# A change to a kernel

A Trainium2 kernel in raw Bass. Each change is traced through the code before it is run; then its result is given, and at the end why.

## The inputs

From the reference program:

~~~python
D_MODEL = 1024
BATCH = 1
SEQ = 512
DEPTH = 1
HEAD_DIM = 128
MIX_WIDTH = D_MODEL
GDN_WIDTH = MIX_WIDTH // 2
RET_WIDTH = MIX_WIDTH - GDN_WIDTH
GDN_HEADS = GDN_WIDTH // HEAD_DIM
RET_HEADS = RET_WIDTH // HEAD_DIM
SHORT_CONV = 4
FFN_CONV = 3
D_FF = ((8 * D_MODEL // 3 + 255) // 256) * 256
CHUNK = 64
RET_ROPE_BASE = 10000.0
EPS = 1e-6
IN_SPLITS = (GDN_WIDTH, GDN_WIDTH, GDN_WIDTH, GDN_WIDTH, GDN_HEADS, GDN_HEADS,
             RET_WIDTH, RET_WIDTH, RET_WIDTH, RET_WIDTH)
IN_COLS = 4 * GDN_WIDTH + 2 * GDN_HEADS + 4 * RET_WIDTH
DEPTH_2 = 2
N_ATTN_HEADS = 8
HEAD_DIM_2 = D_MODEL // 16
ATTN_DIM = N_ATTN_HEADS * HEAD_DIM_2
Q_BLOCK = 128
FORGET_BIAS_MEAN = 3.0
POOL_WINDOWS = (2, 4, 8, 16)
N_POOL_GROUPS = len(POOL_WINDOWS)
POOL_GROUP_DIM = D_MODEL // 8
POOL_DIM = N_POOL_GROUPS * POOL_GROUP_DIM
EVEN_IN_DIM = 3 * ATTN_DIM + N_ATTN_HEADS + POOL_DIM
EVEN_MIX_DIM = ATTN_DIM + POOL_DIM
CONV_DIM = D_MODEL
CONV_WIDTH = 31
D_FF_2 = 2816
def setup_inputs(seed=0):
    out = dict(first_inputs(seed))
    for name, value in second_inputs(seed + 1).items():
        if name != "x":
            out[name + "_2"] = value
    return out
def setup_inputs(seed=0):
    import zlib
    import numpy as np
    out = dict(_drawn_inputs(seed))
    spreads = {}
    factors = {'gdn_norm_w': 5.494,
     'mlp_norm_w': 3.598,
     'even_q_norm_g_2': 5.637,
     'even_k_norm_g_2': 4.501,
     'odd_dw_b_2': 3.266,
     'odd_ln_b_2': 6.625,
     'ffn_conv_b_2': 3.185}
    for name, (base, spread) in spreads.items():
        noise = np.random.default_rng([zlib.crc32(name.encode()), seed]).standard_normal(out[name].shape)
        drawn = base * np.exp(spread * noise) if base else spread * noise
        out[name] = __import__('jax').numpy.asarray(drawn.astype(out[name].dtype))
    for name, factor in factors.items():
        out[name] = (out[name] * factor).astype(out[name].dtype)
    return out
~~~

## The kernel

This version passes the check below. Parts that the changes do not touch are left out, as marked.

~~~python
from collections import namedtuple
from contextlib import ExitStack
import numpy as np
import concourse.bass as bass
from concourse import mybir
F32 = mybir.dt.float32
F32R = mybir.dt.float32r
ALU = mybir.AluOpType
ACT = mybir.ActivationFunctionType
AX = mybir.AxisListType.X
P = 128
S = 512
D = 1024
DK = D // P
TB = S // P
F_FF = 2816
FC = F_FF // P
HEADS = 4
AH, AD = 8, 64
TAPS_GDN, TAPS_FF, TAPS_DW = 4, 3, 31
WINDOWS = (2, 4, 8, 16)
EPS = 1e-6
PACKED = 5
SHIFTED = S + 4 * (PACKED - 1)
SHIFT_LOADS = 16
LAG, KEPT = 3, 4
BLK = DK * P
# ... lines 28 to 34 stand in the diff
            ln_g=DK, ln_b=DK, dw_b=DK, pool_scale=len(WINDOWS), gdn_norm=1, q_norm=1, k_norm=1,
            a_log=1, ab_bias=1, b_f=1, gdn_conv=12 * TAPS_GDN, mlp_conv=2 * FC * TAPS_FF,
            ffn_conv0=2 * FC * TAPS_FF, ffn_conv1=2 * FC * TAPS_FF, ffn_bias0=2 * FC, ffn_bias1=2 * FC,
            dw=DK * TAPS_DW)
COL_AT, _at = {}, 0
for _n, _w in COLS.items():
# ... lines 41 to 67 left out
    def give(self, sem):
        self.made[sem] = self.made.get(sem, 0) + 1
        self.newest = sem
        return sem
# ... lines 72 to 83 left out
COMMON = 3 * DK * S + RAWS * BLK + 2 * RING * BLK + NCOLS + SMALL + 4 * S + DK + TB + 1
ARENA = 212800 // 4 - COMMON - 24
SEMS = """cols_ready cols_rest consts_ready mix_ready mask_ready decay_ready even_ready out_stored
 hi_ready lo_ready block_done evac eps_ready vec_step act_step
 nh_ready sq_ready nl_ready acc_done stat_done root_done rcol_done rcol_ready wfe_ready
 sqb_ready accb_done second_sum both_roots
 tap_done conv_done silu_done glu_done ah_ready al_ready
# ... lines 91 to 98 stand in the diff
 att_done att_hi att_low
 sigmoid_done conf_glu taps_done taps_used pivot_done pivot_ready
 u_chunks u_square u_squared ln_sums ln_done delta_square delta_ready variance rstd_ready ln_scaled ln_silu ln_hi ln_low""".split()
def allocate(nc, ctx):
    def sb(name, shape, dt=F32):
        return ctx.enter_context(nc.sbuf_tensor(name, shape, dt))
    consts = sb("consts", [P, SMALL])
    return names(
        res=sb("res", [P, DK, S]), nh=sb("nh", [P, DK, S], F32R), nl=sb("nl", [P, DK, S], F32R),
        raw=sb("raw", [P, RAWS, BLK]), wh=sb("wh", [P, RING, BLK], F32R), wl=sb("wl", [P, RING, BLK], F32R),
        cols=sb("cols", [P, NCOLS]), consts=consts, ones=consts[:, 0:P], ident=consts[:, P:2 * P],
        acc=sb("acc", [P, S]), r=sb("r", [P, S]), sq=sb("sq", [P, 2, S]), wfe=sb("wfe", [P, DK]), rcol=sb("rcol", [P, TB]),
        eps=sb("eps", [P, 1]),
        bank=[ctx.enter_context(nc.psum_tensor(f"bank{i}", [P, S], F32)) for i in range(8)],
        raw_ready=[ctx.enter_context(nc.semaphore(f"raw_ready{i}")) for i in range(RAWS)],
        packed=[ctx.enter_context(nc.semaphore(f"packed{i}")) for i in range(KEPT)],
        shifted=[ctx.enter_context(nc.semaphore(f"shifted{i}")) for i in range(KEPT)],
        x_ready=[ctx.enter_context(nc.semaphore(f"x_ready{i}")) for i in range(DK)],
        **{s: ctx.enter_context(nc.semaphore(s)) for s in SEMS})
def col(c, name, k=0, parts=P):
    at = COL_AT[name] + k
    return c.cols[0:parts, at:at + 1]
def odd_blocks(t, lv):
    return t.rearrange("p (b two w) -> p b two w", two=2, w=1 << lv)[:, :, 1, :]
def heads_view(t):
    return t.rearrange("p (h n) -> p h n", h=HEADS)
def tensor_program(c, m1, ff, m2, cf, e):
    n = Counts()
    bank = c.bank
    held = {}
    at = dict(piece=0, group=0)
    def mm(out, lhsT, rhs, start, stop):
        return e.matmul(out, lhsT, rhs, start=start, stop=stop, skip_group_check=True)
    def split_product(out, wh, wl, xh, xl, start, stop):
        mm(out, wh, xh, start, False)
        mm(out, wh, xl, False, False)
        return mm(out, wl, xh, False, stop)
    def take(j):
        if j in held:
            e.wait_ge(c.evac, held[j] + 1)
        held[j] = at["group"]
        at["group"] += 1
# ... lines 141 to 144 left out
    def piece(j, xh, xl, ks, first=True, last=True, ready=None, base=0):
        g = at["piece"]
        at["piece"] += 1
        e.wait_ge(c.lo_ready, g + 1)
        for i, k in enumerate(ks):
            if ready is not None:
                e.wait_ge(ready, base + k + 1)
            done = split_product(bank[j][:, :], c.wh[:, g % RING, i * P:(i + 1) * P], c.wl[:, g % RING, i * P:(i + 1) * P],
                                 xh[:, k, :], xl[:, k, :], first and i == 0, last and i == len(ks) - 1)
        done.then_inc(n.give(c.block_done), 1)
    def first_pair():
        at["piece"] += 2
        for j, k in [(0, 0), (0, 1), (1, 0), (1, 1)] + [(j, k) for k in range(2, DK) for j in range(2)]:
            if k == 0:
                e.wait_ge(c.lo_ready, j + 1)
            if j == 0 or k == 0:
                e.wait_ge(c.nl_ready, k + 1)
            done = split_product(bank[j][:, :], c.wh[:, j, k * P:(k + 1) * P], c.wl[:, j, k * P:(k + 1) * P],
                                 c.nh[:, k, :], c.nl[:, k, :], k == 0, k == DK - 1)
            if k == DK - 1:
                done.then_inc(n.give(c.block_done), 1)
    def token_pieces(ready=None, base=0, between=None, fn=None):
        for w in range(RING):
            g = at["piece"]
            at["piece"] += 1
            e.wait_ge(c.lo_ready, g + 1)
            if ready is not None:
                e.wait_ge(ready, base + 2 * w + 2)
            for t in range(TB):
                if w == 0:
                    take(t)
                for k in (2 * w, 2 * w + 1):
                    ts, ws = slice(t * P, (t + 1) * P), slice((k % 2) * S, (k % 2 + 1) * S)
                    done = split_product(bank[t][:, :], c.nh[:, k, ts], c.nl[:, k, ts],
                                         c.wh[:, g % RING, ws], c.wl[:, g % RING, ws], k == 0, k == DK - 1)
            done.then_inc(n.give(c.block_done), 1)
            for i in (between or {}).get(w, ()):
                fn(i)
    def token_sums(i, j=7):
        vacate(j)
        e.wait_ge(c.acc_done, (DK - 1) * (i + 1))
        mm(bank[j][:, :], c.ones[:, :], c.acc[:, :], True, True).then_inc(n.give(c.stat_done), 1)
    def root_columns(j):
        for t in range(TB):
            done = mm(bank[j][:, t:t + 1], c.r[0:8, t * P:(t + 1) * P], c.ident[0:8, 0:1], True, True)
        done.then_inc(n.give(c.rcol_done), 1)
    def feed_forward(i):
# ... lines 192 to 198 left out
        for m in range(DK):
            j = (2 * FC + m) % 6
            take(j)
            k0 = 0
# ... lines 203 to 208 left out
        piece(j, yh, yl, range(HEADS), ready=ready, base=base)
# ... lines 210 to 239 left out
    def head_sum(i):
# ... lines 241 to 243 left out
        mm(bank[m1.sum_bank[i % 6]][:, :], c.ones[:, :], m1.hsq[i], True, True).then_inc(n.give(c.head_summed), 1)
    for i in range(12):
# ... lines 246 to 258 left out
        if i == 1:
            vacate(6)
            e.wait_ge(c.decay_rows, 1)
            for t in range(TB):
                done = e.transpose(bank[6][:, t * 64:(t + 1) * 64], m1.rows[0:64, t * P:(t + 1) * P], c.ident[0:64, 0:64])
            done.then_inc(n.give(c.gcols_done), 1)
        if i == 2:
            for h in (0, 1):
                if h == 1:
                    e.wait_ge(c.gcols_ready, 1)
                mm(bank[7 - h % 2][:, :], m1.select[0:64, h * P:(h + 1) * P], m1.rows[0:64, :], True, True).then_inc(n.give(c.spread), 1)
        if i == 4:
            for h in (2, 3):
                e.wait_ge(c.spread_used, h - 1)
                mm(bank[7 - h % 2][:, :], m1.select[0:64, h * P:(h + 1) * P], m1.rows[0:64, :], True, True).then_inc(n.give(c.spread), 1)
# ... lines 274 to 284 left out
    hs = [slice(h * P, (h + 1) * P) for h in range(HEADS)]
    def four(j, fn):
        for h in range(HEADS):
            done = fn(h, bank[j][:, hs[h]])
        return done
    def chunk_bank(t, g):
        i = 4 * t + g
# ... lines 292 to 298 stand in the diff
            t, cs = i - 1, slice((i - 1) * P, i * P)
            if t == 0:
                e.wait_ge(c.head_logged, 12)
                e.wait_ge(c.head_scaled, 12)
            four(chunk_bank(t, 0), lambda h, o: e.transpose(o, m1.gk[:, h, cs], c.ident[:, :])).then_inc(n.give(c.chunk_ready), 1)
            four(chunk_bank(t, 1), lambda h, o: mm(o, m1.gk[:, h, cs], m1.gk[:, h, cs], True, True)).then_inc(n.give(c.chunk_ready), 1)
            four(chunk_bank(t, 2), lambda h, o: mm(o, m1.gk[:, h, cs], m1.gq[:, h, cs], True, True)).then_inc(n.give(c.chunk_ready), 1)
# ... lines 306 to 356 stand in the diff
        e.wait_ge(c.o_squared, t + 1)
        if t >= 1:
            e.wait_ge(c.o_logged, t)
        mm(bank[7][:, :], c.ones[:, :], m1.osq, True, True).then_inc(n.give(c.o_summed), 1)
    e.wait_ge(c.nw_ready, TB - 1)
    for t in range(TB):
        if t > 0:
            e.wait_ge(c.state_ready, t)
        for h in range(HEADS):
            o = bank[2][:, hs[h]]
            done = mm(o, m1.U[:, t, hs[h]], m1.vb[:, t, hs[h]], True, t == 0)
            if t > 0:
                done = mm(o, m1.nw[t][:, hs[h]], m1.state[t % 2][:, hs[h]], False, True)
        done.then_inc(n.give(c.u_done), 1)
        down_slices(t % 2, m1.yrh, m1.yrl)
        e.wait_ge(c.u_ready, t + 1)
        if t < TB - 1:
            four(3, lambda h, o: mm(o, m1.kd[:, t, hs[h]], m1.u[:, hs[h]], True, True)).then_inc(n.give(c.ds_done), 1)
        if t >= 2:
            e.wait_ge(c.o_used, t - 1)
        for h in range(HEADS):
            o = bank[4 + t % 2][:, hs[h]]
            if t > 0:
                mm(o, m1.state[t % 2][:, hs[h]], m1.qd[:, h, t * P:(t + 1) * P], True, False)
            done = mm(o, m1.u[:, hs[h]], m1.qk[:, t, hs[h]], t == 0, True)
        done.then_inc(n.give(c.o_done), 1)
        if t >= 1:
            chunk_sum(t - 1)
    down_slices(0, m1.yrh, m1.yrl)
    chunk_sum(TB - 1)
    down_slices(1, m1.yrh, m1.yrl)
    down_slices(0, m1.yrh, m1.yrl)
# ... lines 389 to 392 left out
    small = dict(read=None)
    def small_product(lhsT, rhs, done, read, j=7):
        if j == 7:
            e.wait_ge(*small["read"])
# ... lines 397 to 399 left out
        mm(bank[j][:, :], lhsT, rhs, True, True).then_inc(n.give(done), 1)
# ... lines 401 to 409 left out
    def second_sum(w):
        if w == 1:
# ... lines 412 to 414 left out
            mm(bank[6][:, :], c.ones[:, :], m2.accb, True, True).then_inc(n.give(c.stat_done), 1)
# ... lines 416 to 446 left out
    def flip(s):
        p, t = att[s]
        if s == 0:
            e.wait_ge(c.att_logged, 2)
            vacate(5)
        else:
            e.wait_ge(c.turned_ready, 2 * s)
        for q in range(2):
            e.wait_ge(c.weights_ready, 2 * s + q + 1)
            for j in range(t + 1):
                done = e.transpose(bank[4 + q][:, j * P:(j + 1) * P], m2.p[s % 2][q][:, j * P:(j + 1) * P], c.ident[:, :])
            done.then_inc(n.give(c.turned), 1)
    def output(s):
# ... lines 460 to 465 left out
        for j in range(t + 1):
            for q in range(2):
                lo = q * AD
                done = mm(bank[6][lo:lo + AD, t * P:(t + 1) * P], m2.v[:, j, p * P + lo:p * P + lo + AD],
                          m2.pt[s % 2][q][:, j * P:(j + 1) * P], j == 0, j == t)
        done.then_inc(n.give(c.att_done), 1)
# ... lines 472 to 498 left out
    def taps(ch):
# ... lines 500 to 506 left out
        for m in range(PACKED):
# ... lines 508 to 512 left out
            for j in range(4):
                at_w = (4 * m + j) * 32
                done = mm(bank[4 + q][32 * j:32 * j + 32, :], cf.packed[:, i, at_w:at_w + 32], cf.shifted[:, i, j, 4 * m:4 * m + S],
                          m == 0, m == PACKED - 1)
        done.then_inc(n.give(c.taps_done), 1)
    for ch in range(DK):
# ... lines 519 to 528 left out
        if ch == LAG + 1:
            e.wait_ge(c.taps_used, 1)
            mm(bank[6][:, :], c.ones[:, :], cf.u[:, 0, :], True, True).then_inc(n.give(c.pivot_done), 1)
# ... lines 532 to 535 left out
    mm(bank[6][:, :], c.ones[:, :], cf.u[:, DK - 1, :], False, True).then_inc(n.give(c.ln_done), 1)
    e.wait_ge(c.u_square, DK)
    mm(bank[7][:, :], c.ones[:, :], c.sq[:, (DK - 1) % 2, :], False, True).then_inc(n.give(c.ln_done), 1)
# ... lines 539 to 542 left out
    e.wait_ge(c.lo_ready, g + 3)
    for k in range(DK):
        for step, (w, x, ready) in enumerate(((c.wh, cf.yh, c.ln_hi), (c.wl, cf.yh, c.ln_hi), (c.wh, cf.yl, c.ln_low))):
            e.wait_ge(ready, k + 1)
            for j in range(3):
                done = mm(bank[j][:, :], w[:, (g + j) % RING, k * P:(k + 1) * P], x[:, k, :],
                          k == 0 and step == 0, k == DK - 1 and step == 2)
                if k == DK - 1 and step == 2:
                    done.then_inc(n.give(c.block_done), 1)
# ... lines 552 to 556 left out
def scalar_program(c, m1, ff, m2, cf, e):
    n = Counts()
    bank = c.bank
    at = dict(feed=0, group=0)
    def act(out, in_, func, sem, **kw):
        return e.activation(out, in_, func, **kw).then_inc(n.give(sem), 1)
    def settle():
        sem, count = n.latest()
        e.wait_ge(sem, count)
    def feed():
        s = at["feed"]
        at["feed"] += 1
        if s >= NPIECES:
            return
        w = PIECES[s][2]
        e.wait_ge(c.raw_ready[s % RAWS], 16 * (s // RAWS + 1))
        if s >= RING:
            e.wait_ge(c.block_done, s - RING + 1)
        act(c.wh[:, s % RING, 0:w], c.raw[:, s % RAWS, 0:w], ACT.Copy, c.hi_ready)
    def group(k=1):
        at["group"] += k
        e.wait_ge(c.evac, at["group"])
# ... lines 579 to 610 left out
    def feed_forward(i, conv, bias):
# ... lines 612 to 614 left out
        for b in range(blocks + 2):
            if b < blocks:
# ... lines 617 to 627 left out
                act(ff.conv[:, b % 4, :], ff.pad[:, b % 3, TAPS_FF - 1:], ACT.Identity if bias else ACT.Copy, c.tap_done,
                    scale=col(c, conv, b * TAPS_FF + TAPS_FF - 1), **kw)
# ... lines 630 to 682 left out
    for i in range(12):
        feed()
        group()
        act(m1.g[i // HEADS][:, i % HEADS, :], m1.pad[:, i % 3, TAPS_GDN - 1:TAPS_GDN - 1 + S], ACT.Copy, c.gdn_tap,
            scale=col(c, "gdn_conv", i * TAPS_GDN + TAPS_GDN - 1))
# ... lines 688 to 690 left out
        if i in (3, 5, 7, 9):
            h = (i - 3) // 2
            e.wait_ge(c.ret_done, TB * h + TB)
            act(m1.oret[:, h, :], bank[4 + h % 2][:, :], ACT.Copy, c.ret_copied)
        if i in (4, 6):
            first = 0 if i == 4 else 2
            e.wait_ge(c.dec_ready, 2 if i == 4 else HEADS + 1)
            for t in range(TB):
                for h in (first, first + 1):
                    act(m1.M[:, t, h * P:(h + 1) * P], m1.M[:, t, h * P:(h + 1) * P], ACT.Exp, c.act_step, scale=-1.0,
                        bias=m1.gcols[:, t, 32 + h:33 + h])
            pair = m1.qk[:, :, first * P:(first + 2) * P]
            act(pair, pair, ACT.Exp, c.act_step)
# ... lines 704 to 709 left out
        if i in (3, 5):
            for h in ((0, 1) if i == 3 else (2, 3)):
                e.wait_ge(c.spread_taken, h + 1)
                act(m1.qd[:, h, :], bank[7 - h % 2][:, :], ACT.Exp, c.spread_used)
        if i == 8:
            square_heads(m1.gk, 0)
        if i == 9:
            e.preload_act_table_set(ROOTS)
            e.wait_ge(c.ret_copied, HEADS)
            square_heads(m1.oret, 4)
        if i == 10:
            square_heads(m1.gq, 8)
            roots_of(0, 4, 1.0)
        if i == 11:
            roots_of(4, 2, 1.0 / P)
    roots_of(6, 2, 1.0 / P)
    roots_of(8, 4, 1.0)
# ... lines 727 to 754 stand in the diff
        act(m1.nw[t], bank[1 + t][:, :], ACT.Copy, c.nw_ready, scale=-1.0)
    def o_root(t):
        e.wait_ge(c.o_summed, t + 1)
        if t >= 1:
            e.wait_ge(c.o_used, t)
        act(m1.ort, bank[7][:, :], ACT.Ln, c.o_logged, bias=c.eps[:, 0:1], scale=1.0 / P)
        settle()
        act(m1.ort, m1.ort, ACT.Exp, c.o_rooted, scale=-0.5)
    def o_high(t):
        e.wait_ge(c.o_mix, t + 1)
        act(m1.ygh[:, :, t * P:(t + 1) * P], heads_view(m1.o[t % 2]), ACT.Copy, c.o_hi)
    for t in range(TB):
        e.wait_ge(c.u_done, t + 1)
        act(m1.u, bank[2][:, :], ACT.Copy, c.u_ready)
# ... lines 769 to 837 left out
    def turn(s):
        w = (s % TB + 1) * P
        for q in range(2):
            e.wait_ge(c.turned, 2 * s + q + 1)
            act(m2.pt[s % 2][q][:, 0:w], bank[4 + q][:, 0:w], ACT.Copy, c.turned_ready)
# ... lines 843 to 896 left out
    act(cf.rstd, cf.rstd, ACT.Exp, c.rstd_ready, scale=-0.5)
# ... lines 898 to 912 left out
def vector_program(c, m1, ff, m2, cf, e):
    n = Counts()
    bank = c.bank
    at = dict(feed=0, piece=0)
    def tt(out, a, b, op, sem):
        return e.tensor_tensor(out, a, b, op).then_inc(n.give(sem), 1)
    def ts(out, a, s1, op0, sem, s2=None, op1=None):
        if op1 is None:
            return e.tensor_scalar(out, a, s1, None, op0).then_inc(n.give(sem), 1)
        return e.tensor_scalar(out, a, s1, s2, op0, op1).then_inc(n.give(sem), 1)
    def stt(out, a, s, b, op0, op1, sem):
        return e.scalar_tensor_tensor(out=out, in0=a, scalar=s, in1=b, op0=op0, op1=op1).then_inc(n.give(sem), 1)
    def clear(t, sem=None, value=0.0):
        e.memset(t, value).then_inc(n.give(sem or c.vec_step), 1)
    def settle():
        sem, count = n.latest()
        e.wait_ge(sem, count)
    def feed():
        s = at["feed"]
        at["feed"] += 1
        if s >= NPIECES:
            return
        w = PIECES[s][2]
        e.wait_ge(c.hi_ready, s + 1)
        tt(c.wl[:, s % RING, 0:w], c.raw[:, s % RAWS, 0:w], c.wh[:, s % RING, 0:w].bitcast(F32), ALU.subtract, c.lo_ready)
    def arrive(pieces=1):
        at["piece"] += pieces
        e.wait_ge(c.block_done, at["piece"])
# ... lines 941 to 957 left out
    def scaled(out, j, sem=None):
        tt(out, bank[j][:, :], c.r[:, :], ALU.mult, sem or c.evac)
# ... lines 960 to 1016 left out
    def rope(s):
# ... lines 1018 to 1020 left out
        e.stream_shuffle(m1.ropes[2 + s % 2], x, [i ^ 1 for i in range(32)]).then_inc(n.give(c.vec_step), 1)
# ... lines 1022 to 1088 left out
    def head_scale(i):
        e.wait_ge(c.head_root, i + 1)
        x = (m1.gk, m1.oret, m1.gq)[i // 4][:, i % 4, :]
        if i // 4 == 2:
            stt(x, x, float(P) ** -0.5, m1.hsq[i], ALU.mult, ALU.mult, c.head_scaled)
        else:
            tt(x, x, m1.hsq[i], ALU.mult, c.head_scaled)
    for i in range(12):
# ... lines 1097 to 1101 left out
        if i == 0:
            e.wait_ge(c.gates_logged, 1)
            e.wait_ge(c.ea_ready, 1)
            a, b = slice(0, HEADS), slice(32, 32 + HEADS)
            ts(m1.az[a, :], m1.z[a, :], 0.0, ALU.max, c.vec_step)
            ts(m1.az[b, :], m1.z[b, :], 0.0, ALU.min, c.vec_step)
            settle()
            tt(m1.az[a, :], m1.az[a, :], m1.ln[a, :], ALU.add, c.vec_step)
            tt(m1.rows[b, :], m1.az[b, :], m1.ln[b, :], ALU.subtract, c.vec_step)
            settle()
            ts(m1.az[a, :], m1.az[a, :], m1.ea[a, :], ALU.mult, c.vec_step, -1.0, ALU.mult)
            settle()
            for t in range(TB):
                cs = slice(t * P, (t + 1) * P)
                e.tensor_tensor_scan(m1.rows[a, cs], c.ones[a, :], m1.az[a, cs], 0.0, ALU.mult, ALU.add).then_inc(
                    n.give(c.decay_rows if t == TB - 1 else c.vec_step), 1)
# ... lines 1118 to 1121 left out
        if i in (3, 5):
            e.wait_ge(c.gcols_ready, 1)
            if i == 3:
                e.wait_ge(c.mask_ready, 16)
# ... lines 1126 to 1133 left out
        if i == 7:
            e.wait_ge(c.decayed, 1)
            ts(m1.cd[:, :, :], m1.qd[:, :, :].rearrange("p h (t s) -> p t h s", s=P)[:, :, :, P - 1], 1.0, ALU.mult, c.vec_step)
        if i >= 1:
            convolve(i - 1)
        if i == 11:
# ... lines 1140 to 1146 stand in the diff
        def src(g):
            e.wait_ge(c.chunk_ready, 4 * t + g + 1)
            return bank[2 + (4 * t + g) % 6]
        b = heads_view(src(0)[:, :])
        tt(heads_view(m1.kbg[:, t, :]), b, over_tokens(m1.kbgs[:, t, :]), ALU.mult, c.vec_step)
        tt(heads_view(m1.kd[:, t, :]), b, over_tokens(m1.kds[:, t, :]), ALU.mult, c.chunk_used)
# ... lines 1153 to 1221 stand in the diff
            e.wait_ge(c.gdn_low, t - 1)
        stt(m1.o[t % 2], bank[4 + t % 2][:, :], col(c, "gdn_norm"), m1.ort, ALU.mult, ALU.mult, c.o_used)
        settle()
        tt(heads_view(m1.o[t % 2]), heads_view(m1.o[t % 2]), m1.gg[:, :, t * P:(t + 1) * P], ALU.mult, c.o_mix)
    def o_low(t):
        e.wait_ge(c.o_hi, t + 1)
        cs = slice(t * P, (t + 1) * P)
        tt(m1.ygl[:, :, cs], heads_view(m1.o[t % 2]), m1.ygh[:, :, cs].bitcast(F32), ALU.subtract, c.gdn_low)
    for t in range(TB):
        if t > 0 and t < TB - 1:
            e.wait_ge(c.o_done, t)
            tt(heads_view(m1.state[(t + 1) % 2]), heads_view(m1.state[t % 2]), over_tokens(m1.cd[:, t, :]), ALU.mult, c.vec_step)
        arrive()
        add_block(t % 2, 1 + t)
        feed()
        if t < TB - 1:
            e.wait_ge(c.ds_done, t + 1)
            if t == 0:
                ts(m1.state[1], bank[3][:, :], 1.0, ALU.mult, c.state_ready)
            else:
                settle()
                tt(m1.state[(t + 1) % 2], m1.state[(t + 1) % 2], bank[3][:, :], ALU.add, c.state_ready)
            settle()
        if t >= 1:
            if t == 1:
                e.wait_ge(c.gg_silu, HEADS)
# ... lines 1248 to 1252 left out
    arrive()
# ... lines 1254 to 1342 left out
    e.tensor_tensor_scan(m2.rows[0:AH, :], m2.unit[0:AH, :], z, 0.0, ALU.mult, ALU.add).then_inc(n.give(c.f_rows), 1)
# ... lines 1344 to 1370 left out
    def normed(s):
        w = (s % TB + 1) * P
        for q in range(2):
            e.wait_ge(c.powers, 2 * s + q + 1)
            e.reciprocal(m2.rsum[:, q:q + 1], m2.sum[:, q:q + 1]).then_inc(n.give(c.vec_step), 1)
# ... lines 1376 to 1507 left out
def sync_program(c, m1, m2, cf, d, out, e):
    n = Counts()
    def load(to, src, sem):
        e.dma_start(to, src).then_inc(sem, 16)
    def raw(s):
        name, i, w = PIECES[s]
        if s >= RAWS:
            e.wait_ge(c.lo_ready, s - RAWS + 1)
        load(c.raw[:, s % RAWS, 0:w], d[name][i], c.raw_ready[s % RAWS])
    def chunk(k):
        load(c.res[:, k, :], d["x"][:, k, :], c.x_ready[k])
    def shift(ch):
# ... lines 1520 to 1522 left out
        load(cf.packed[:, i, :], d["packed"][ch], c.packed[i])
        e.wait_ge(c.conf_glu, ch + 1)
        for j in range(4):
            for g in range(4):
                load(cf.shifted[32 * g:32 * g + 32, i, j, :], cf.pad[32 * j:32 * j + 32, ch % 2, g:g + SHIFTED], c.shifted[i])
    load(c.cols[:, 0:DK], d["cols"][:, 0:DK], c.cols_ready)
# ... lines 1529 to 1537 left out
    load(c.consts[:, :], d["consts"], c.consts_ready)
    load(c.cols[:, DK:], d["cols"][:, DK:], c.cols_rest)
    even = PIECE_AT[("even_in", 0)]
    for s in range(3, NPIECES):
        if s == 4:
            load(m1.tables, d["tables"], c.mix_ready)
            load(m1.select, d["select"], c.mix_ready)
        if s == 6:
            load(m1.masks, d["masks"], c.mask_ready)
# ... lines 1547 to 1553 stand in the diff
            load(m2.select, d["even_select"], c.even_ready)
            load(m2.sums, d["even_sums"], c.even_ready)
            load(m2.causal, d["causal"], c.even_ready)
        for ch in range(DK):
            if s == PIECE_AT[("pw1", 2 * ch + 1)] + 8:
                shift(ch)
        raw(s)
# ... lines 1561 to 1564 left out
def build(nc, d, out):
    with ExitStack() as ctx:
# ... lines 1567 to 1573 left out
        def slots(A, first, count=None):
            if count is None:
                return A[:, first * S:(first + 1) * S]
            return A[:, first * S:(first + count) * S].rearrange("p (k s) -> p k s", s=S)
        A = arena(ctx, "mixer1", 0, arena=([P, ARENA], F32))["arena"]
        small, at = {}, SLOTS * S
        for name, shape in dict(gcols=(TB, 64), kds=(TB, HEADS), kbgs=(TB, HEADS), beta=(TB, HEADS), cd=(TB, HEADS)).items():
            w = shape[0] * shape[1]
            small[name] = A[:, at:at + w].rearrange("p (a b) -> p a b", b=shape[1])
            at += w
        small["ea"] = A[:, at:at + 1]
        low = slots(A, 35)
        m1 = names(
            rq=slots(A, 0, 4), rk=slots(A, 4, 4), rv=slots(A, 8, 4), decay=slots(A, 12, 4), pt=slots(A, 16, 3),
            decay_all=A[:, 12 * S:16 * S], ropes=[slots(A, 19 + i) for i in range(4)],
            g=[slots(A, 23, 4), slots(A, 27, 4), slots(A, 31, 4)], gk=slots(A, 23, 4), gq=slots(A, 27, 4), gv=slots(A, 31, 4),
            pad=A[:, 35 * S:35 * S + 3 * (TAPS_GDN - 1 + S)].rearrange("p (k s) -> p k s", s=TAPS_GDN - 1 + S),
            masks=A[:, 39 * S - 2 * P:39 * S], above=A[:, 39 * S - 2 * P:39 * S - P], below=A[:, 39 * S - P:39 * S],
            qd=slots(A, 39, 4), M=slots(A, 43, 4), qk=slots(A, 47, 4),
            tables=A[:, 43 * S:45 * S], cos=slots(A, 43), sin=slots(A, 44), z=slots(A, 45), az=slots(A, 46), ln=slots(A, 47),
            select=slots(A, 42),
# ... lines 1595 to 1602 stand in the diff
            **arena(ctx, "gdn_low", 23 * S, ygl=([P, HEADS, S], F32R)), **arena(ctx, "gdn_high", 43 * S, ygh=([P, HEADS, S], F32R)))
        own = arena(ctx, "ff", 0, yh=([P, FC, S], F32R), yl=([P, FC, S], F32R), pad=([P, 3, TAPS_FF - 1 + S], F32),
                    conv=([P, 4, S], F32))
        ff = names(sqb=[own["conv"][:, 0, :], own["conv"][:, 1, :]], accb=own["conv"][:, 2, :], **own)
        B = arena(ctx, "even", 0, arena=([P, ARENA], F32))["arena"]
        small, at = {}, 49 * S
        for name, w in dict(causal=P, sums=P + len(WINDOWS) * 16, qs=1, nmax=2, sum=2, rsum=2, part=2).items():
            small[name] = B[:, at:at + w]
            at += w
        assert at <= 50 * S
        def with_past(first):
            return B[:, first * S:first * S + 2 * (16 + S)].rearrange("p (k s) -> p k s", s=16 + S)
        m2 = names(
            q=slots(B, 0, 4), k=slots(B, 4, 4), v=slots(B, 8, 4), nrow=slots(B, 12, 4), ndiag=slots(B, 16, 4),
            hsq=[slots(B, 20), slots(B, 21)], q1=slots(B, 22), s=[slots(B, 22), slots(B, 23)],
            z=slots(B, 24), az=slots(B, 25), ln=slots(B, 26), unit=slots(B, 27),
            p=[[slots(B, 24), slots(B, 25)], [slots(B, 26), slots(B, 27)]], r1=slots(B, 28),
            pt=[[c.sq[:, 0, :], c.sq[:, 1, :]], [c.acc[:, :], slots(B, 28)]],
            select=B[0:AH, 29 * S:31 * S], rows=slots(B, 31), pool=with_past(33), win=with_past(37), mixed=slots(B, 48),
            wpool=B[:, 50 * S:51 * S].rearrange("p (k s) -> p k s", s=P), accb=ff.accb,
            half_ones=small["sums"][:, 0:P], count=small["sums"][:, P:], **small,
# ... lines 1624 to 1648 left out
def shape_constants():
    i = np.arange(P)
    out = dict(consts=np.concatenate([np.ones((P, P)), np.eye(P)], 1))
    out["select"] = np.concatenate([np.repeat((i == h)[:, None] * 1.0, P, 1) for h in range(HEADS)], 1)
    out["even_select"] = np.concatenate([np.repeat((i == h)[:AH, None] * 1.0, P, 1) for h in range(AH)], 1)
    out["causal"] = np.where(i[None, :] <= i[:, None], 0.0, NEG)
    out["masks"] = np.concatenate([np.where(i[None, :] < i[:, None], 0.0, -NEG), np.where(i[None, :] >= i[:, None], 0.0, NEG)], 1)
# ... lines 1656 to 1667 stand in the diff
    rel = np.arange(S)[None, :] - i[:, None]
    out["decay"] = np.concatenate([np.where(rel >= 0, np.exp(rel * np.log(1.0 - 2.0 ** (-5.0 - h))), 0.0) * P ** -0.5
                                   for h in range(HEADS)], 1)
    return {k: np.ascontiguousarray(v.astype(np.float32)) for k, v in out.items()}
def lay_out(a):
    def blocks(w, order=None):
        k, m = w.shape[0] // P, w.shape[1] // P
        t = w.reshape(k, P, m, P).transpose(2, 1, 0, 3)
        return np.ascontiguousarray((t if order is None else t[order]).reshape(-1, P, k * P))
    def token_blocks(w):
        return np.ascontiguousarray(w.reshape(4, 2, P, S).transpose(0, 2, 1, 3).reshape(4, P, 2 * S))
    def narrow(parts):
        w = np.zeros((D, P), np.float32)
        for at, v in parts:
            w[:, at:at + v.shape[1]] = v
        return np.ascontiguousarray(w.reshape(DK, P, P).transpose(1, 0, 2).reshape(1, P, DK * P))
    def vector(v):
        return v.reshape(-1, P).T
# ... lines 1686 to 1688 left out
    def padded(v):
        out = np.zeros((P, 1), np.float32)
# ... lines 1691 to 1694 left out
    gq, gk, gv, gg = (w[:, i * g:(i + 1) * g] for i in range(4))
    ab = w[:, 4 * g:4 * g + 2 * HEADS]
    rq, rk, rv, rg = (w[:, 4 * g + 2 * HEADS + i * g:4 * g + 2 * HEADS + (i + 1) * g] for i in range(4))
    d = dict(x=np.ascontiguousarray(a["x"][0].T.reshape(DK, P, S).transpose(1, 0, 2)))
    d["w_in"] = np.concatenate([blocks(rq), blocks(rk), token_blocks(rv), blocks(gk), blocks(gq), blocks(gv), blocks(rg),
                                blocks(gg)])
# ... lines 1701 to 1755 left out
~~~

## The check

Each version is built for the chip and then run in the instruction-level simulator with its race detector on. The run must end, and the outputs must be finite and agree with the reference within bounds. A version can fail by a data race, a semaphore race, a deadlock, NaN or inf, wrong values, a read of memory that it has not written, or a refusal by the build. The simulator fills memory that was never written with NaN and refuses most reads of bytes that still belong to an earlier tile.

## Change 1, to the kernel above

~~~diff
--- before.py
+++ after.py
@@ -28,7 +28,9 @@
 RAWS = 3
 RING = 4
 NEG = -3.0e38
-LEVELS = 7
+LEVELS = 5
+Q = 32
+NB = P // Q
 ROOTS = "natural_log_exp_and_others"
 SLOTS = 51
 COLS = dict(attn_norm=DK, mlp_norm=DK, final_norm=DK, even_norm=DK, odd_norm=DK, ffn_norm0=DK, ffn_norm1=DK,
@@ -91,8 +93,9 @@
  ea_ready gates_for_act gates_logged rope_done
  ret_scored ret_weighed ret_done ret_copied decay_rows gcols_done gcols_ready spread spread_taken spread_used dec_ready decayed
  gdn_tap gdn_conv gdn_silu head_squared head_summed head_logged head_root head_scaled
- chunk_ready chunk_used first_T flipped first_U rg_silu gg_silu ret_mix ret_hi ret_low
- z_done z_ready grown level_done T_flipped T_ready nw_done nw_ready u_done u_ready ds_done state_ready
+ chunk_ready chunk_used rg_silu gg_silu ret_mix ret_hi ret_low
+ z_done z_ready grown level_done T_ready cleared far_done far_z far_taken
+ nw_done nw_ready u_done u_ready ds_done state_ready
  o_done o_squared o_summed o_logged o_rooted o_used o_mix o_hi gdn_low
  f_for_act f_logged f_rows att_squared att_summed att_logged att_root att_scaled
  mixed_ready pooled pool_hi pool_low forget_done forget_row forget_read scores_done scored powers weights_ready turned turned_ready
@@ -292,7 +295,7 @@
         if i >= 6:
             e.wait_ge(c.chunk_used, i - 5)
         return 2 + i % 6
-    for i in range(8):
+    for i in range(6):
         take(i % 2)
         piece(i % 2, c.nh, c.nl, range(DK))
         if 1 <= i <= TB:
@@ -306,51 +309,93 @@
             if t == 0:
                 e.wait_ge(c.gdn_silu, 12)
             four(chunk_bank(t, 3), lambda h, o: e.transpose(o, m1.gv[:, h, cs], c.ident[:, :])).then_inc(n.give(c.chunk_ready), 1)
-        if i >= 6:
-            e.wait_ge(c.chunk_used, 4 * TB)
-            for t in ((0, 1) if i == 6 else (2, 3)):
-                e.wait_ge(c.first_T, t + 1)
-                four(2 + t, lambda h, o: e.transpose(o, m1.T[:, t, hs[h]], c.ident[:, :])).then_inc(n.give(c.flipped), 1)
+    parts = []
+    for i in (6, 7):
+        parts += [(i % 2, at["piece"] + i - 6, k) for k in range(0, DK, 2)]
+    parts = iter(parts)
+    def gate_part():
+        j, g, k0 = next(parts)
+        if k0 == 0:
+            take(j)
+            e.wait_ge(c.lo_ready, g + 1)
+            at["piece"] = g + 1
+        for k in (k0, k0 + 1):
+            ws = slice(k * P, (k + 1) * P)
+            done = split_product(bank[j][:, :], c.wh[:, g % RING, ws], c.wl[:, g % RING, ws], c.nh[:, k, :], c.nl[:, k, :],
+                                 k == 0, k == DK - 1)
+        if k0 == DK - 2:
+            done.then_inc(n.give(c.block_done), 1)
+    def blocks_of(pair):
+        return [(t, h, b, (t % 2) * HEADS + h) for t in (2 * pair, 2 * pair + 1) for h in range(HEADS) for b in range(NB)]
+    def turn(lv, pair):
+        if lv == 0:
+            e.wait_ge(c.mask_ready, 16 * 3)
+        else:
+            e.wait_ge(c.level_done, 2 * (lv - 1) + pair + 1)
+        for t, h, b, at8 in blocks_of(pair):
+            rows, w = slice(b * Q, (b + 1) * Q), (t * HEADS + h) * Q
+            done = mm(bank[2 + pair][rows, at8 * Q // 2:(at8 + 1) * Q // 2], m1.M[rows, t, h * P + b * Q:h * P + (b + 1) * Q],
+                      odd_blocks(m1.U3[rows, w:w + Q], lv), True, True)
+        done.then_inc(n.give(c.z_done), 1)
+    def grow(lv, pair):
+        e.wait_ge(c.z_ready, 2 * lv + pair + 1)
+        e.wait_ge(c.T_ready, 2 * (lv - 1) + pair + 1)
+        for t, h, b, at8 in blocks_of(pair):
+            rows, w, z = slice(b * Q, (b + 1) * Q), (t * HEADS + h) * Q, (t * HEADS + h) * Q // 2
+            done = mm(bank[4 + pair][rows, at8 * Q // 2:(at8 + 1) * Q // 2], m1.T3[rows, w:w + Q],
+                      m1.Z3[rows, z:z + Q // 2], True, True)
+        done.then_inc(n.give(c.grown), 1)
+    all16 = [(t, h, slice((t * HEADS + h) * Q, (t * HEADS + h + 1) * Q)) for t in range(TB) for h in range(HEADS)]
+    def turn_pairs():
+        e.wait_ge(c.level_done, 2 * LEVELS)
+        for t, h, w in all16:
+            for b in (0, 2):
+                done = mm(bank[6][b * Q:(b + 1) * Q, w], m1.M[(b + 1) * Q:(b + 2) * Q, t, h * P + b * Q:h * P + (b + 1) * Q],
+                          m1.U3[(b + 1) * Q:(b + 2) * Q, w], True, True)
+        done.then_inc(n.give(c.far_done), 1)
+    def grow_pairs():
+        e.wait_ge(c.T_ready, 2 * LEVELS)
+        e.wait_ge(c.far_z, 2)
+        for t, h, w in all16:
+            for b in (0, 2):
+                rows = slice(b * Q, (b + 1) * Q)
+                mm(bank[7][rows, w], m1.T3[rows, w], m1.Z5[rows, w], True, True)
+            done = mm(bank[7][Q:2 * Q, w], m1.Z5[0:Q, w], m1.T3[0:Q, w], True, True)
+        done.then_inc(n.give(c.far_done), 1)
+    def turn_halves():
+        e.wait_ge(c.far_taken, 9)
+        for t in range(TB):
+            for h in range(HEADS):
+                at8 = (t % 2) * HEADS + h
+                done = mm(bank[2 + t // 2][0:2 * Q, at8 * 2 * Q:(at8 + 1) * 2 * Q], m1.M[2 * Q:P, t, h * P:h * P + 2 * Q],
+                          m1.U[2 * Q:P, t, h * P + 2 * Q:(h + 1) * P], True, True)
+            if t % 2:
+                done.then_inc(n.give(c.far_done), 1)
+    def grow_halves():
+        e.wait_ge(c.far_z, 4)
+        for t in range(TB):
+            for h in range(HEADS):
+                at8, w = (t % 2) * HEADS + h, slice((t * HEADS + h) * 2 * Q, (t * HEADS + h + 1) * 2 * Q)
+                done = mm(bank[4 + t // 2][0:2 * Q, at8 * 2 * Q:(at8 + 1) * 2 * Q], m1.T6[:, w], m1.Z6[:, w], True, True)
+            if t % 2:
+                done.then_inc(n.give(c.far_done), 1)
+    e.wait_ge(c.chunk_used, 4 * TB)
+    for lv in range(LEVELS):
+        turn(lv, 0)
+        turn(lv, 1)
+        if lv:
+            grow(lv, 0)
+            grow(lv, 1)
+        gate_part()
+    turn_pairs()
+    gate_part()
+    grow_pairs()
+    gate_part()
+    turn_halves()
+    gate_part()
+    grow_halves()
     down_slices(0, m1.yrh, m1.yrl, c.ret_low, 0)
-    jobs = [(lv, t) for lv in range(1, LEVELS) for t in range(TB)]
-    half = P // 2
-    def turn(i):
-        lv, t = jobs[i]
-        if lv == 1:
-            e.wait_ge(c.first_U, t + 1)
-        else:
-            e.wait_ge(c.level_done, i - TB + 1)
-        if i >= 2:
-            e.wait_ge(c.z_ready, i - 1)
-        for h in range(HEADS):
-            done = mm(bank[6 + i % 2][:, h * half:(h + 1) * half], m1.M[:, t, hs[h]], odd_blocks(m1.U[:, t, hs[h]], lv), True, True)
-        done.then_inc(n.give(c.z_done), 1)
-    def grow(i):
-        lv, t = jobs[i]
-        e.wait_ge(c.z_ready, i + 1)
-        if i >= 2:
-            e.wait_ge(c.level_done, i - 1)
-        if i == 0:
-            e.wait_ge(c.first_U, TB)
-        if lv > 1:
-            e.wait_ge(c.T_ready, i - TB + 1)
-        for h in range(HEADS):
-            done = mm(bank[2 + i % 2][:, h * half:(h + 1) * half], m1.T[:, t, hs[h]], m1.Z[i % 3][:, h * half:(h + 1) * half], True, True)
-        done.then_inc(n.give(c.grown), 1)
-    def flip_inverse(i):
-        lv, t = jobs[i]
-        e.wait_ge(c.level_done, i + 1)
-        if i >= 2:
-            e.wait_ge(c.T_ready, i - 1)
-        four(4 + i % 2, lambda h, o: e.transpose(o, m1.U[:, t, hs[h]], c.ident[:, :])).then_inc(n.give(c.T_flipped), 1)
-    for i in range(len(jobs) + 2):
-        if i < len(jobs):
-            turn(i)
-        if i >= 2:
-            grow(i - 2)
-        if 3 <= i < len(jobs) - TB + 3:
-            flip_inverse(i - 3)
-    e.wait_ge(c.level_done, len(jobs))
+    e.wait_ge(c.far_taken, 11)
     for t in range(1, TB):
         four(1 + t, lambda h, o: mm(o, m1.kbg[:, t, hs[h]], m1.U[:, t, hs[h]], True, True)).then_inc(n.give(c.nw_done), 1)
     def chunk_sum(t):
@@ -727,28 +772,50 @@
     feed()
     for q in (9, 10, 11):
         silu(q)
-    for i in range(9):
-        if i < 8:
-            if i:
-                feed()
-            group()
+    def ret_high(i):
+        e.wait_ge(c.ret_mix, i + 1)
+        act(m1.yrh[:, i, :], c.sq[:, i % 2, :], ACT.Copy, c.ret_hi)
+    def gate_silu(i):
+        group()
         if i < HEADS:
             act(c.sq[:, i % 2, :], c.sq[:, i % 2, :], ACT.Silu, c.rg_silu)
-        elif i < 8:
+        else:
             act(m1.gg[:, i - HEADS, :], m1.gg[:, i - HEADS, :], ACT.Silu, c.gg_silu)
+    for i in range(TB + 3):
+        if i:
+            feed()
+        gate_silu(i)
         if 1 <= i <= HEADS:
-            e.wait_ge(c.ret_mix, i)
-            act(m1.yrh[:, i - 1, :], c.sq[:, (i - 1) % 2, :], ACT.Copy, c.ret_hi)
-        if i == 8:
-            e.preload_act_table_set(ROOTS)
-        if i >= 7:
-            for t in ((0, 1) if i == 7 else (2, 3)):
-                e.wait_ge(c.flipped, t + 1)
-                act(m1.U[:, t, :], bank[2 + t][:, :], ACT.Copy, c.first_U)
-    feed()
-    for i in range((LEVELS - 2) * TB):
-        e.wait_ge(c.T_flipped, i + 1)
-        act(m1.T[:, i % TB, :], bank[4 + i % 2][:, :], ACT.Copy, c.T_ready)
+            ret_high(i - 1)
+    feed()
+    U16 = m1.U.rearrange("p t (h n) -> p (t h) n", n=P)
+    T6 = m1.T6.rearrange("p (a n) -> p a n", n=2 * Q)
+    small = m1.U3.rearrange("p (a n) -> p a n", n=Q)
+    e.wait_ge(c.cleared, 2)
+    e.wait_ge(c.level_done, 2 * LEVELS)
+    for b in (2, 3):
+        rows = slice(b * Q, (b + 1) * Q)
+        act(U16[rows, :, rows], small[rows], ACT.Copy, c.far_taken)
+    e.wait_ge(c.far_done, 1)
+    rows = slice(2 * Q, 3 * Q)
+    act(m1.Z5[rows, :], bank[6][rows, :], ACT.Copy, c.far_z)
+    for b in (0, 1):
+        rows = slice(b * Q, (b + 1) * Q)
+        act(U16[rows, :, rows], small[rows], ACT.Copy, c.far_taken)
+    e.wait_ge(c.T_ready, 2 * LEVELS)
+    for b in (0, 1):
+        rows = slice(b * Q, (b + 1) * Q)
+        act(T6[rows, :, rows], m1.T3[rows, :].rearrange("p (a n) -> p a n", n=Q), ACT.Copy, c.far_taken)
+    e.wait_ge(c.far_done, 2)
+    act(U16[0:Q, :, Q:2 * Q], bank[7][0:Q, :].rearrange("p (a n) -> p a n", n=Q), ACT.Copy, c.far_taken, scale=-1.0)
+    e.wait_ge(c.far_done, 4)
+    act(m1.Z6[:, S:2 * S], bank[3][0:2 * Q, :], ACT.Copy, c.far_z)
+    gate_silu(TB + 3)
+    e.preload_act_table_set(ROOTS)
+    e.wait_ge(c.far_done, 6)
+    act(U16[0:2 * Q, 2 * HEADS:, 2 * Q:P], bank[5][0:2 * Q, :].rearrange("p (a n) -> p a n", n=2 * Q), ACT.Copy, c.far_taken,
+        scale=-1.0)
+    feed()
     at["group"] += 8
     for t in range(1, TB):
         e.wait_ge(c.nw_done, t)
@@ -1140,7 +1207,6 @@
             for q in range(4):
                 head_scale(q)
     convolve(11)
-    ident = c.ident.unsqueeze(1).to_broadcast([P, HEADS, P])
     def over_tokens(t):
         return t.unsqueeze(2).to_broadcast([P, HEADS, P])
     def chunk(t):
@@ -1153,69 +1219,94 @@
         tt(m1.M[:, t, :], src(1)[:, :], m1.M[:, t, :], ALU.mult, c.chunk_used)
         tt(m1.qk[:, t, :], src(2)[:, :], m1.qk[:, t, :], ALU.mult, c.chunk_used)
         tt(heads_view(m1.vb[:, t, :]), heads_view(src(3)[:, :]), over_tokens(m1.beta[:, t, :]), ALU.mult, c.chunk_used)
-    def first_inverse(t):
-        tt(heads_view(m1.T[:, t, :]), heads_view(m1.M[:, t, :]), m1.level0.unsqueeze(1).to_broadcast([P, HEADS, P]), ALU.mult, c.vec_step)
-        settle()
-        tt(heads_view(m1.T[:, t, :]), ident, heads_view(m1.T[:, t, :]), ALU.subtract, c.first_T)
     def ret_low(h):
         e.wait_ge(c.ret_hi, h + 1)
         tt(m1.yrl[:, h, :], c.sq[:, h % 2, :], m1.yrh[:, h, :].bitcast(F32), ALU.subtract, c.ret_low)
-    for i in range(9):
-        if i < 8:
-            arrive()
-            if i < HEADS:
-                if i >= 2:
-                    ret_low(i - 2)
-                    settle()
-                scaled(c.sq[:, i % 2, :], i % 2)
-            else:
-                scaled(m1.gg[:, i - HEADS, :], i % 2)
-            if i == 0:
-                for q in range(4, 12):
-                    head_scale(q)
-                settle()
-            feed()
-        if 1 <= i <= TB:
+    def gate_block(i):
+        arrive()
+        if i < HEADS:
+            scaled(c.sq[:, i % 2, :], i % 2)
+        else:
+            scaled(m1.gg[:, i - HEADS, :], i % 2)
+    for i in range(TB + 1):
+        if i in (2, 3):
+            ret_low(i - 2)
+            settle()
+        gate_block(i)
+        if i == 0:
+            for q in range(4, 12):
+                head_scale(q)
+            settle()
+        feed()
+        if i:
             e.wait_ge(c.rg_silu, i)
             if i == 1:
                 e.wait_ge(c.head_scaled, 12)
             tt(c.sq[:, (i - 1) % 2, :], c.sq[:, (i - 1) % 2, :], m1.oret[:, i - 1, :], ALU.mult, c.ret_mix)
             chunk(i - 1)
-        if i == TB:
-            ret_low(2)
-        if i == TB + 1:
+    ret_low(2)
+    for h in range(HEADS):
+        tt(m1.qd[:, h, :], m1.qd[:, h, :], m1.gq[:, h, :], ALU.mult, c.vec_step)
+    settle()
+    clear(m1.U, c.cleared)
+    clear(m1.T6, c.cleared)
+    def columns(pair, w):
+        return slice(pair * 2 * HEADS * w, (pair + 1) * 2 * HEADS * w)
+    def mask_turned(lv, pair):
+        e.wait_ge(c.z_done, 2 * lv + pair + 1)
+        w = Q // 2
+        tt(m1.Z3[:, columns(pair, w)].rearrange("p (a w) -> p a w", w=w),
+           bank[2 + pair][:, 0:2 * HEADS * w].rearrange("p (a w) -> p a w", w=w),
+           m1.levels[:, lv * w:(lv + 1) * w].unsqueeze(1).to_broadcast([P, 2 * HEADS, w]), ALU.mult, c.z_ready)
+    def take_grown(lv, pair):
+        if lv:
+            e.wait_ge(c.grown, 2 * (lv - 1) + pair + 1)
+            z = bank[4 + pair][:, 0:HEADS * Q]
+        else:
+            settle()
+            z = m1.Z3[:, columns(pair, Q // 2)]
+        u = odd_blocks(m1.U3[:, columns(pair, Q)], lv)
+        tt(u, u, z.rearrange("p (b w) -> p b w", w=1 << lv), ALU.subtract, c.level_done)
+    def flip(pair):
+        settle()
+        e.transpose(m1.T3[:, columns(pair, Q)], m1.U3[:, columns(pair, Q)]).then_inc(n.give(c.T_ready), 1)
+    U16 = m1.U.rearrange("p t (h n) -> p (t h) n", n=P)
+    T6 = m1.T6.rearrange("p (a n) -> p a n", n=2 * Q)
+    for lv in range(LEVELS):
+        if lv == 0:
+            gate_block(TB + 1)
+            e.wait_ge(c.mask_ready, 16 * 3)
+        if lv == LEVELS - 1:
+            gate_block(TB + 2)
+        mask_turned(lv, 0)
+        if lv:
+            mask_turned(lv, 1)
+        take_grown(lv, 0)
+        flip(0)
+        if lv == 0:
+            mask_turned(lv, 1)
+        take_grown(lv, 1)
+        flip(1)
+        if lv in (0, LEVELS - 1):
+            feed()
+        if lv == 1:
             ret_low(3)
-            settle()
-            e.wait_ge(c.mask_ready, 32)
-            first_inverse(0)
-            first_inverse(1)
-        if i == TB + 2:
-            first_inverse(2)
-            first_inverse(3)
-            for h in range(HEADS):
-                tt(m1.qd[:, h, :], m1.qd[:, h, :], m1.gq[:, h, :], ALU.mult, c.vec_step)
+    e.wait_ge(c.far_done, 1)
+    ts(m1.Z5[0:Q, :], bank[6][0:Q, :], 1.0, ALU.mult, c.far_z)
+    e.wait_ge(c.far_done, 2)
+    rows = slice(2 * Q, 3 * Q)
+    ts(U16[rows, :, 3 * Q:P], bank[7][rows, :].rearrange("p (a n) -> p a n", n=Q), -1.0, ALU.mult, c.far_taken)
+    rows = slice(Q, 2 * Q)
+    ts(T6[rows, :, 0:Q], bank[7][rows, :].rearrange("p (a n) -> p a n", n=Q), -1.0, ALU.mult, c.far_taken)
+    e.wait_ge(c.far_done, 3)
+    ts(m1.Z6[:, 0:S], bank[2][0:2 * Q, :], 1.0, ALU.mult, c.far_z)
+    gate_block(TB + 3)
+    feed()
+    e.wait_ge(c.far_done, 5)
+    ts(U16[0:2 * Q, 0:2 * HEADS, 2 * Q:P], bank[4][0:2 * Q, :].rearrange("p (a n) -> p a n", n=2 * Q), -1.0, ALU.mult, c.far_taken)
     arrive()
     add_block(0, 0)
     feed()
-    jobs = [(lv, t) for lv in range(1, LEVELS) for t in range(TB)]
-    def mask_turned(i):
-        lv, t = jobs[i]
-        e.wait_ge(c.z_done, i + 1)
-        if i >= 3:
-            e.wait_ge(c.grown, i - 2)
-        half = P // 2
-        tt(heads_view(m1.Z[i % 3][:, 0:2 * P]), heads_view(bank[6 + i % 2][:, 0:2 * P]),
-           m1.levels[:, (lv - 1) * half:lv * half].unsqueeze(1).to_broadcast([P, HEADS, half]), ALU.mult, c.z_ready)
-    def take_grown(i):
-        lv, t = jobs[i]
-        e.wait_ge(c.grown, i + 1)
-        u = odd_blocks(m1.U[:, t, :], lv)
-        tt(u, u, bank[2 + i % 2][:, 0:2 * P].rearrange("p (b w) -> p b w", w=1 << lv), ALU.subtract, c.level_done)
-    for i in range(len(jobs) + 2):
-        if i < len(jobs):
-            mask_turned(i)
-        if i >= 2:
-            take_grown(i - 2)
     def o_mix(t):
         e.wait_ge(c.o_rooted, t + 1)
         if t >= 2:
@@ -1547,7 +1638,8 @@
             load(m1.decay_all, d["decay"], c.decay_ready)
         if s == 32:
             e.wait_ge(c.head_scaled, 12)
-            load(m1.all_levels, d["levels"], c.mask_ready)
+            load(m1.levels, d["levels"], c.mask_ready)
+            load(m1.U3, d["units"], c.mask_ready)
         if s == even + 9:
             e.wait_ge(c.block_done, even + 3)
             load(m2.wpool[:, :, :], d["wpool"], c.even_ready)
@@ -1595,8 +1687,8 @@
             rows=slots(A, 22), d=c.sq[:, 0, :].rearrange("p (t s) -> p t s", s=P),
             hsq=[slots(A, i) for i in (19, 20, 21, 22, 16, 17, 4, 5, 12, 13, 14, 15)], sum_bank=(6, 7, 2, 3, 4, 5),
             oret=slots(A, 0, 4), kbg=slots(A, 4, 4), kd=slots(A, 8, 4), vb=slots(A, 12, 4), gg=slots(A, 0, 4),
-            all_levels=A[:, 16 * S:17 * S], level0=A[:, 16 * S:16 * S + P], levels=A[:, 16 * S + P:17 * S],
-            T=slots(A, 23, 4), U=slots(A, 27, 4), Z=[slots(A, 31 + i) for i in range(3)],
+            levels=A[:, 16 * S:16 * S + LEVELS * Q // 2], Z3=A[:, 16 * S + P:16 * S + P + S // 2], T3=slots(A, 17), U3=slots(A, 22),
+            Z5=slots(A, 31), Z6=A[0:2 * Q, 32 * S:34 * S], T6=A[0:2 * Q, 23 * S:25 * S], U=slots(A, 27, 4),
             nw=[None, slots(A, 34), slots(A, 22), slots(A, 31)], state=[slots(A, 16), slots(A, 17)], u=slots(A, 7),
             o=[slots(A, 5), slots(A, 6)], ort=slots(A, 4), osq=c.sq[:, 0, :], **small,
             **arena(ctx, "ret_low", 18 * S, yrl=([P, HEADS, S], F32R)), **arena(ctx, "ret_high", 35 * S, yrh=([P, HEADS, S], F32R)),
@@ -1656,12 +1748,13 @@
     t = np.arange(16)
     count = np.concatenate([np.repeat((1.0 / np.minimum(t + 1, w))[None], P, 0) for w in WINDOWS], 1)
     out["even_sums"] = np.concatenate([(i[:, None] // AD == i[None, :] // AD) * 1.0, count], 1)
+    r = np.arange(Q)
     levels = []
     for lv in range(LEVELS):
-        a, b = i[:, None] >> lv, i[None, :] >> lv
-        mask = ((a >> 1) == (b >> 1)) * (a == b + 1) * 1.0
-        levels.append(mask if lv == 0 else mask.T[:, (i >> lv) % 2 == 1])
-    out["levels"] = np.concatenate(levels, 1)
+        a, b = r[None, :] >> lv, r[:, None] >> lv
+        levels.append((((a >> 1) == (b >> 1)) * (a == b + 1) * 1.0)[:, (r >> lv) % 2 == 1])
+    out["levels"] = np.tile(np.concatenate(levels, 1), (NB, 1))
+    out["units"] = np.tile(np.eye(Q), (NB, S // Q))
     angle = 1.0 / (10000.0 ** np.linspace(0.0, 1.0, P // 2, dtype=np.float32).astype(np.float64))
     phase = (np.arange(S, dtype=np.float32)[None, :] * np.repeat(angle, 2).astype(np.float32)[:, None]).astype(np.float64)
     out["tables"] = np.concatenate([np.cos(phase), np.where(i % 2, 1.0, -1.0)[:, None] * np.sin(phase)], 1)
~~~

### Trace

1. The diff in order.
 - Constants: LEVELS 7 to 5, Q=32, NB=4.
 - SEMS: first_T, flipped, first_U, T_flipped go; cleared, far_done, far_z, far_taken come. Four for four.
 - Tensor: the gate loop ends at 6 pieces; pieces 6 and 7 become eight `gate_part` calls on banks 0/1. New `turn`/`grow` on banks 2-5, `turn_pairs`/`grow_pairs` on 6/7, `turn_halves`/`grow_halves` on 2-5.
 - Scalar: gate activations re-ordered, copies into U, T6, Z5, Z6.
 - Vector: `gate_block`, clears of U and T6, masked levels, a 32x32 transpose into T3, half of the far copies.
 - Sync: `levels` and `units`, both on mask_ready.
 - Layout: levels, Z3 (slot 16), T3 (17), U3 (22), T6 (23-24), U (27-30), Z5 (31), Z6 (32-33).
 - Constants made on the host: levels [128,80], units [128,512].

2. Is the algebra the same inverse? M is strictly lower, and U is the inverse of I + M transposed. At level lv, `turn` gives M^T U_odd within one 32-block, the mask keeps column block = row block + 1, and `grow` gives T3^T Z = U Z, subtracted. At lv 0 U is the identity (`np.tile(np.eye(Q), (NB, S // Q))`), so Z3 is subtracted directly. Far blocks: bank 6 = M21^T U22, bank 7 = U11 Z, stored with -1.0. T6 needs U^T of the upper 64x64; its lower-left is -(Z^T T3), which `mm(bank[7][Q:2 * Q, w], m1.Z5[0:Q, w], m1.T3[0:Q, w]` supplies. Halves repeat this at 64. The algebra agrees.

3. Shapes. Pair 0 holds t=0,1: 8 blocks, U3 columns 0..255, Z3 0..127, PSUM 0..127. At lv 0 odd_blocks gives [128,128,1], at lv 4 [128,8,16]; bank[4+pair][:, 0:128] regroups alike. Mask lv occupies columns 16lv..16lv+15; the last ends at 80, and Z3 begins at 128 and ends at 384 of 512. Halves: at8*64 up to 512, one bank; Z6 and T6 are 16*64=1024, two slots. The U16 writes for pair 1, `2 * HEADS:`, match bank 5's 8 blocks. All fit.

4. Who writes the new buffers before reads, and do old tenants survive? U3 is DMAed into slot 22 (hsq[3], formerly rows), levels into slot 16 (hsq[4]), behind `e.wait_ge(c.head_scaled, 12)`. T3's slot 17 was hsq[5], also consumed by then. yrl covers 18-21, clear of both. `clear(m1.U)` overwrites gq: tensor readers finished because chunk(3) waits chunk_ready 16, and the vector qd product is followed by `settle()`. T6 overwrites gk, same closure. Z5/Z6 overwrite gv, whose transposes were counted in chunk_ready. Only quadrants 0 and 2 of Z5 are filled, and only those are read. The zero part of U comes from the clear; the scalar waits cleared 2, and tensor reads U after far_taken 9.

5. mask_ready: two loads share it in flight. The Trainium skill's DMA page warns that partial counts mean nothing when two DMAs share a semaphore. Readers wait `16 * 3`, the total of three loads, so neither can be outstanding. The old wait for 16 precedes head_scaled 12, so the later loads cannot feed it.

6. Level loop, counted. z_done after turn(lv,pair) is 2lv+pair+1, and mask_turned waits that. z_ready goes pair 0, pair 1, even at lv 0 where take_grown(0) sits between. grow(1,0) waits z_ready 3 and T_ready 1; take_grown(1,0) waits grown 1. Middle, lv 2: turn waits level_done 3 and 4. Last, lv 4 gives level_done 9, 10 and T_ready 10. Reuse: turn overwrites bank 2+pair only after level_done, which follows mask_turned; flip overwrites T3 only after grown; mask_turned(lv) overwrites Z3 after grown(lv-1). At lv 0 the vector's own Z3 read is preceded by settle on z_ready, and flip settles on level_done. Nothing is open.

7. Could several row tiles writing one bank collide? The Trainium skill's PSUM page measures errors for two row tiles in one bank and quadrant. In `turn` and `grow`, rows b feed quadrant b only. In turn_pairs, row tile b+1 feeds quadrant b; in grow_pairs quadrants 0, 1, 2 get tiles 0, 0, 2. One tile per quadrant. Every such product is a single start=True matmul, so cleared bits harm nothing; gate parts accumulate alone in banks 0 and 1.

8. Scalar and vector read bank 6 together (rows 64-95 against 0-31) and bank 7 together (0-31 against 32-95). Is that a conflict? The same page says different quadrants of a bank may be accessed at once. After that, tensor writes bank 3 while vector reads 2, and bank 5 while 4 is read: different banks.

9. far counts. far_taken: scalar 2+2+2+1=7, vector 2, giving 9; then one each, 11. turn_halves waits 9, nw waits 11. Increments 10 and 11 need far_done 5 and 6, issued after that wait. far_z: 2 before grow_pairs, 4 before grow_halves; the third needs far_done 3, which follows far_z 2. far_done: 1, 2, 3, 4, 5, 6 as the waits name.

10. Gate parts and feeds. Calls: five in the level loop plus three after equals eight, as the parts list holds. Part 1 takes bank 0 after gate 4's evac; part 5 (lv 4) takes bank 1 after gate_block(5), which is at vector lv 0. gate_block(6) at vector lv 4 needs part 4, issued at tensor lv 3. gate_block(7) needs part 8, after turn_halves; tensor holds that before grow_halves. Vector feeds: 5+1+1+1=8, as before. Scalar feeds: six in the loop, one after, one at the end: 8, as before.

11. Can the feeds lock? The vector lv 0 feed pairs with the scalar feed at i=6, reached after gate_silu(5), whose evac precedes it. The lv 4 feed pairs with the feed after gate_silu(6), whose evac is at the start of lv 4. The vector's last feed waits for the scalar's last, which waits far_done 6; that needs far_z 4, whose vector part was issued before. ret_low(3) at lv 1 needs ret_hi 4 from scalar i=4. No cycle appears.

12. Later tenants: nw[2] (slot 22), nw[3] (31) and state[1] (17) are written only after nw_done or ds_done, both after far_taken 11. Banks 2-4 for nw were last read by copies inside that count. gg slots 0-3 replace oret after the ret_mix reads, with settles between.

13. Legality: vector instructions have at most one PSUM input, and matmul starts lie at 0/32/64/96, which the skill's TensorE page admits. The vector transpose is used as 32x32 blocks, the form that VectorE offers. Whether the builder takes fp32 there, or start 96, the Trainium skill does not settle.

14. No fault follows from the printed lines. The riskiest new access is the concurrent scalar and vector reading of banks 6 and 7, closed by the disjoint `rows` slices; next is the T3 rewrite, closed by `e.wait_ge(c.grown, ...)`. The forecast is a pass, with residual doubt on builder rules and left-out lines.

Verdict before the run: it passes the check (chance of passing: 80 in 100).

### Result

The version deadlocked.

~~~text
DeadlockException: Deadlock detected!
simulate(): machine quiescent with 52 timeline(s) still parked — deadlock:
  core 0 I-12174: parked on SemWait { wait: SyncWait { sync_type: semaphore, id: 190, ant_name: Some("far_done"), wait_mode: sem_ge_imm, wait_value: Some(2), wait_reg: None }, receive_overhead_ns: 7 }
  core 0 I-15231: parked on SemWait { wait: SyncWait { sync_type: semaphore, id: 128, ant_name: Some("lo_ready"), wait_mode: sem_ge_imm, wait_value: Some(37), wait_reg: None }, receive_overhead_ns: 0 }
  core 0 I-15955: parked on SemWait { wait: SyncWait { sync_type: semaphore, id: 96, ant_name: Some("barrier_Pool_Activation_PE_DVE_SP_gather"), wait_mode: sem_ge_imm, wait_value: Some(4), wait_reg: None }, receive_overhead_ns: 8 }
[cut]
~~~

## Trying a fix

The printed `lo_ready` 37 fits sync's raw(39), since 39 - RAWS + 1 = 37, so piece 36 was never fed. `far_done` 2 fits vector; the other compute lines are cut. With gate pieces likely 25 to 32, scalar's first feed, before silu(9), takes piece 29, its loop takes 30 to 35, and the feed after the loop takes 36, waiting for `block_done` 33. The change gives that count only after turn_halves, which waits `far_taken` 9; grow_pairs before it waits `far_z` 2. Scalar supplies both only after this feed, a cycle. Step 11 paired this feed one vector feed too early. Scalar must release these copies before waiting for gate 7. After the Z6 copy, every scalar product ahead of that gate part is out, and vector's matching feed still follows.

~~~diff
--- before.py
+++ after.py
@@ -788,5 +788,4 @@
         if 1 <= i <= HEADS:
             ret_high(i - 1)
-    feed()
     U16 = m1.U.rearrange("p t (h n) -> p (t h) n", n=P)
     T6 = m1.T6.rearrange("p (a n) -> p a n", n=2 * Q)
@@ -811,4 +810,5 @@
     e.wait_ge(c.far_done, 4)
     act(m1.Z6[:, S:2 * S], bank[3][0:2 * Q, :], ACT.Copy, c.far_z)
+    feed()
     gate_silu(TB + 3)
     e.preload_act_table_set(ROOTS)
~~~

Scalar now reaches `far_z` and `far_taken` without gate 7. By the moved feed, turn_halves has run and its gate part needs nothing more from scalar. Vector's feed after gate_block(7) then gets its piece, and the last scalar feed follows the bank 5 copy while the down product proceeds. The feed total stays eight. A race or build rule in the far blocks, hidden by the deadlock, is the main remaining risk. Chance of passing: 78 in 100.

The patched version passed the check.

The pass confirms that moving this `feed()` cures the deadlock; the patched version was not run on a chip. "Scalar supplies both" is too wide: vector gives one of the two `far_z` and two of the nine `far_taken`. "The feed total stays eight" leaves out the scalar feed before the last three `silu` calls: the total from the first gate block on is nine, and the move leaves it so. The piece numbers rest on left-out lines, as "likely" admits. No order is added in effect, since piece 32 ends after `far_done` 4 anyway, and no part of the change is given up. The printed lines show no second place to mend.

## Why change 1 failed

A refill waits for the product that last used its ring slot, so it must not stand on its queue ahead of a result which that product, or any wait before it on the tensor queue, needs. The rule comes from `e.wait_ge(c.block_done, s - RING + 1)`. Before the change, gate piece 7 needed nothing after this feed on the scalar queue. A chip executing these waits would hang as well: the Trainium skill's page on hangs names unsatisfiable waits as a cause.

The trace in hindsight. Step 11 went wrong: "The lv 4 feed pairs with the feed after gate_silu(6)". The vector's lv 4 feed has index 35 and pairs with the scalar feed at i=6. The sentence before it, "The vector lv 0 feed pairs with the scalar feed at i=6", is off by one in the same way: that feed has index 34 and pairs with the scalar feed at i=5. The post-loop feed pairs with the vector feed after `gate_block(TB + 3)`.

Step 10's totals hid the shift. From the first gate block on, the vector feeds 5+1+1+1+1=9 times, counting the one after `add_block(0, 0)`. The scalar matches only when the `feed()` before the last three `silu` calls is counted: 1+6+1+1=9. The trace found 8 and 8.

It also never put a number into `s - RING + 1` for the post-loop feed. Step 10 already placed part 8 after `turn_halves`, and step 9 noted its wait for `far_taken` 9, so that number against that order would have shown the cycle. Step 11 held only the last feed against the far counts and checked the two earlier ones by evac alone, so its "No cycle appears" was false. Step 14's "No fault follows from the printed lines" rested on it and fell with it. The old code fed index 36 safely, because the waits ahead of gate piece 7 on the tensor queue, the first two `first_T` counts among them, needed nothing that stood after that feed on the scalar queue.

To carry over. When a change moves a product or a refill on its queue, or puts new waits ahead of a product, give every ring-refill call its real index and check that the `block_done` value it waits for is reached without anything later on the refilling engine's own queue.
